# A change to a kernel

A Trainium2 kernel in raw Bass. Each change is traced through the code before it is run; then its result is given, and at the end why.

## The inputs

From the reference program:

~~~python
D_MODEL = 1024
BATCH = 1
SEQ = 256
DEPTH = 1
DEC_BATCH = 8
DEC_SEQ = 1
PAST_LEN = 2048
PAGE_SIZE = 128
D_RNN = D_MODEL
RNN_HEADS = 16
RNN_BLOCK = D_RNN // RNN_HEADS
CONV_W = 4
RG_C = 8.0
SSD_EXPAND = 2
D_INNER = SSD_EXPAND * D_MODEL
SSD_HEAD_DIM = 64
SSD_HEADS = D_INNER // SSD_HEAD_DIM
SSD_GROUPS = 4
HEADS_PER_GROUP = SSD_HEADS // SSD_GROUPS
D_STATE = 128
SSD_CONV_DIM = D_INNER + 2 * SSD_GROUPS * D_STATE
CHUNK = 128
N_EXPERTS = 32
TOP_K = 4
D_EXPERT = D_MODEL
SWIGLU_LIMIT = 7.0
SWIGLU_ALPHA = 1.702
EXPERT_BLOCK = 128
EPS = 1e-6
IN_SPLITS = (D_RNN,
             2 * D_RNN,
             2 * D_RNN + D_INNER,
             2 * D_RNN + D_INNER + SSD_CONV_DIM,
             2 * D_RNN + D_INNER + SSD_CONV_DIM + SSD_HEADS,
             2 * D_RNN + D_INNER + SSD_CONV_DIM + SSD_HEADS + D_MODEL)
N_IN = IN_SPLITS[-1] + D_MODEL
kernel_name = 'hybrid_rglru_ssd_moe_step'
~~~

The reference program's inputs, by name, type and shape:

~~~text
x_prompt: float32 [1, 256, 1024]
x_sample: float32 [8, 1, 1024]
state_lru_conv: float32 [1, 8, 3, 1024]
state_lru_h: float32 [1, 8, 1024]
state_ssd_conv: float32 [1, 8, 3, 3072]
state_ssd: float32 [1, 8, 32, 64, 128]
norm_mix: float32 [1, 1024]
w_in: float32 [1, 1024, 9248]
conv_lru_w: float32 [1, 4, 1024]
conv_lru_b: float32 [1, 1024]
w_rg: float32 [1, 16, 64, 64]
b_rg: float32 [1, 16, 64]
w_ig: float32 [1, 16, 64, 64]
b_ig: float32 [1, 16, 64]
lam: float32 [1, 1024]
w_proj_a: float32 [1, 1024, 1024]
conv_ssd_w: float32 [1, 4, 3072]
conv_ssd_b: float32 [1, 3072]
dt_bias: float32 [1, 32]
a_log: float32 [1, 32]
d_skip: float32 [1, 32]
ssd_norm: float32 [1, 2048]
w_proj_b: float32 [1, 2048, 1024]
w_out: float32 [1, 1024, 1024]
norm_ffn: float32 [1, 1024]
w_router: float32 [1, 1024, 32]
b_router: float32 [1, 32]
w_gate_up: float32 [1, 32, 1024, 2048]
b_gate_up: float32 [1, 32, 2048]
w_down: float32 [1, 32, 1024, 1024]
b_down: float32 [1, 32, 1024]
norm_final: float32 [1024]
~~~

## The kernel

This version passes the check below. Parts that the changes do not touch are left out, as marked.

~~~python
from contextlib import ExitStack
import concourse.bass as bass
from concourse import mybir
from concourse.alu_op_type import AluOpType as ALU
ACT = mybir.ActivationFunctionType
F32 = mybir.dt.float32
U32 = mybir.dt.uint32
I32 = mybir.dt.int32
AXX = mybir.AxisListType.X
P = 128
D = 1024
KT = D // P
TP = 256
TS = 8
NT = TP + TS
# ... lines 16 to 22 left out
E, TOPK, SLOTS = 32, 4, 64
MAXP = -(-NT // SLOTS)
EPS = 1e-6
# ... lines 26 to 28 left out
NCONV = 32
GATE, Z, GA, GB, NPLAIN = 0, 8, 24, 32, 40
# ... lines 31 to 33 left out
FILLED = sum(map(len, FILL))
SLOT = 2048
NSLOT = 12
BIG = 4 * SLOT
HALF = BIG // 2
PLACES = 5
PAIR = 2 * SLOTS
PAIRS = E // 2
UNITS = 6
# ... lines 43 to 46 left out
def build(nc, a):
    with ExitStack() as ctx:
        def sb(name, shape, dt=F32):
            return ctx.enter_context(nc.sbuf_tensor(name, shape, dt))
        def sem(name):
            return ctx.enter_context(nc.semaphore(name))
        ring = sb("ring", [P, NSLOT * SLOT])
        pc_t = sb("plain_conv", [P, (NPLAIN + NCONV) * NT])
        plain_t, conv_t = pc_t[:, 0:NPLAIN * NT], pc_t[:, NPLAIN * NT:(NPLAIN + NCONV) * NT]
        xT_t = sb("xT", [P, KT * NT])
        exn_t = sb("exn", [P, SLOT + KT * NT])
        ex_t, xnT_t = exn_t[:, 0:SLOT], exn_t[:, SLOT:SLOT + KT * NT]
        ident = sb("ident", [P, P])
        ones = sb("ones", [P, P])
        before = sb("before", [P, P])
# ... lines 62 to 71 left out
        xT, xnT = (v[:, :].rearrange("p (k n) -> p k n", n=NT) for v in (xT_t, xnT_t))
        ex = ex_t[0:HEADS, 0:P].rearrange("p (h c) -> p h c", c=P // HEADS)
        stream = [ring[:, s * SLOT:(s + 1) * SLOT] for s in range(NSLOT)]
        LOW = Z * NT + P
        unit = [ring[:, BIG:2 * BIG], conv_t[:, 0:BIG], ring[:, 2 * BIG:3 * BIG], ring[:, 0:BIG], plain_t[:, LOW:LOW + BIG]]
# ... lines 77 to 141 left out
        gates = exn_t[:, 3456:3552].rearrange("p (t e) -> p t e", t=3)
# ... lines 143 to 150 left out
        y_out = plain_t[:, D:2 * D]
        bias_rows = plain_t[:, D:2 * D]
        n_final = conv_t[:, 0:D]
# ... lines 154 to 159 stand in the diff
                size = 1
                for n in shape:
# ... lines 162 to 173 left out
        one_of = scratch(E + 2)
# ... lines 175 to 177 left out
        mark, gates_e = scratch(3, E), scratch(3, E)
        most, passes_f, passes = scratch(1), scratch(1), scratch(1).bitcast(I32)
        scratch = scratch_in(exn_t[:, 4096:4160], 64)
        steps_f, rstd_u, gate_sum, ssq_p = scratch(MAXP), scratch(3), scratch(3), scratch(3)
        ssq, ssq_h = scratch(3), scratch(3, 2)
        pg = rstd_t[:, 0:3 * P].rearrange("p (t w s) -> p t w s", t=3, w=2)
        pgt = rstd_t[:, 3 * P:3 * P + NT]
# ... lines 185 to 187 left out
        eps_col = small[:, 712:713]
        y_rms = rstd[:, 0, :]
        ROWS = (P, P, TS)
# ... lines 191 to 194 left out
        ps = [ctx.enter_context(nc.psum_tensor(f"bank{i}", [P, 512], F32)) for i in range(8)]
# ... lines 196 to 208 left out
        index = {name: n for n, (name, _) in enumerate(uses)}
# ... lines 210 to 213 left out
        filled, emptied = sem("psum_filled"), {"v": sem("psum_emptied_by_dve"), "s": sem("psum_emptied_by_act")}
# ... lines 215 to 219 left out
        def take_bank(eng, name):
            eng.wait_ge(filled, index[name] + 1)
            return bank(name)
        names = """a_ready y_half y_half_copied left_scaled out_left ac_stored acc2_emptied acc_emptied acc_ready bc_stored bias_loaded router_set branch_gated down_bias_loaded cdec_exp
            cdec_ready comb_emptied comb_filled conv_done conv_step da_exp dec_exp dec_in diag_ready
            dskip_loaded dskip_spread dt_exp dt_z ex_set fin_filled final_loaded fs_stored0 fs_stored1
            g1_ready ga_ready gated_ready gates_exp gates_in gates_loaded gates_set copy_ready u1_ready h_ready
# ... lines 227 to 234 stand in the diff
        st_loaded, st_stored = [sem(f"st_loaded{i}") for i in range(4)], [sem(f"st_stored{i}") for i in range(4)]
        place = [(2, 1), (0, 1), (1, 1), (0, 2), (2, 2), (3, 1), (1, 2), (0, 3)]
# ... lines 237 to 239 left out
        p_comb = [ps[6], ps[7], ps[4], ps[5]]
        p_u = [[ps[2], ps[6]], [ps[3], ps[7]], [ps[4], ps[5]]]
# ... lines 242 to 248 stand in the diff
        unit_landed = [sem(f"unit_landed{i}") for i in range(PLACES)]
        half_landed = [sem(f"half_landed{i}") for i in range(PLACES)]
        columns_landed = [sem(f"columns_landed{i}") for i in range(2)]
# ... lines 252 to 259 left out
        def mm(out, w, x, start, stop):
            return nc.tensor.matmul(out, w, x, start=start, stop=stop)
        block = ctx.enter_context(nc.Block())
        @block.sync
        def _(sp):
# ... lines 265 to 291 left out
            for col in W_COL:
                if col == W_COL[1]:
                    load_small()
                for s in range(4):
                    if free_at[s]:
                        sp.wait_ge(S["acc_ready"], free_at[s])
                    sp.dma_start(stream[s].rearrange("p (k c) -> p k c", k=KT),
                                 w_in[:, :, col + 256 * s:col + 256 * s + 256]).then_inc(landed[s], 16)
# ... lines 300 to 302 left out
            def unit_of(j, c):
                if c < 4:
                    return w_gu[2 * j + c // 2, 4 * P * (c % 2):4 * P * (c % 2) + 4 * P, :].rearrange("(p s) n -> p s n", s=4)
                return w_dn[2 * j + c - 4, :, :].rearrange("(p s) n -> p s n", s=8)
            def load_unit(j, c, n):
                sp.dma_start(unit[n], unit_of(j, c).rearrange("p s n -> p (s n)")).then_inc(unit_landed[n], 16)
            def load_half(j, c, n, h, landed):
# ... lines 310 to 315 stand in the diff
            for w, k in ((a["w_proj_a"], KT), (a["w_proj_b"], 2 * KT), (a["w_out"], KT)):
                width = SLOT // k
                wv = w[0].rearrange("(k p) c -> p k c", p=P)
                for c in range(D // width):
                    s = c % 4
                    sp.wait_ge(S["acc_ready"], free_at[s])
                    sp.dma_start(stream[s].rearrange("p (k c) -> p k c", k=k),
                                 wv[:, :, c * width:(c + 1) * width]).then_inc(landed[s], 16)
                    tiles += width // P
                    free_at[s] = tiles
                    if k == 2 * KT and c == 4:
                        sp.wait_ge(S["ysum_ready"], GROUPS + 1)
                        sp.wait_ge(S["yz_ready"], GROUPS + 1)
                        sp.wait_ge(filled, index["gb3"] + 1)
# ... lines 330 to 342 left out
            def load_pair(p, m, q, first=0, split=(), final=False):
                j = PLACES * m + q
                for c in range(first, UNITS):
                    n = (q + c) % PLACES
                    used = 2 * UNITS * PAIRS * p + 2 * UNITS * j + 2 * (c - PLACES)
                    if c in split or final and c == 3:
                        for h in range(2):
                            sp.wait_ge(S["w_used"], used + 1 + h)
                            second = half_landed[n]
                            load_half(j, c, n, h, second if h else unit_landed[n])
                        continue
                    sp.wait_ge(S["w_used"], used + 2)
                    if final and c >= 4:
                        load_half(j, c, n, 0, unit_landed[n])
                    else:
                        load_unit(j, c, n)
                if final:
                    for h in range(2):
# ... lines 361 to 367 stand in the diff
                with sp.Fori(1, PAIRS // PLACES) as m:
                    for q in range(PLACES):
# ... lines 370 to 373 left out
            n_passes = sp.value_load(passes[TS - 1:TS, 0:1], min_val=1, max_val=MAXP)
            with sp.If(n_passes > 1):
                with sp.Fori(1, n_passes) as p:
                    sp.wait_ge(S["w_used"], 2 * UNITS * PAIRS * p)
                    for c in range(3):
                        load_unit(0, c, c)
                    load_half(0, 3, 3, 0, unit_landed[3])
                    load_half(0, 3, 3, 1, half_landed[3])
# ... lines 382 to 395 stand in the diff
            nc.gpsimd.memset(ones[:, :], 1.0)
            link(nc.gpsimd.memset(ident[:, :], 0.0))
# ... lines 398 to 429 left out
            def spread(dst, c, g, landed):
                nc.gpsimd.dma_start(dst, ac_dram[HPG * g:HPG * g + HPG, CHUNK * c:CHUNK * c + CHUNK].unsqueeze(0)
                                    .to_broadcast([P, HPG, CHUNK])).then_inc(landed, 16)
            def load_bc(half):
                for g in range(GROUPS):
                    src = bc_dram[4 * half:4 * half + 4, :].rearrange("b (w g n) -> g b w n", w=2, g=GROUPS)[g]
                    nc.gpsimd.dma_start(bc[half][32 * g:32 * g + 32], src.unsqueeze(0).to_broadcast([32, 4, 2, NS])).then_inc(bc_landed[half], 16)
            def spread_m(i):
                spread(m_dec[i % 2], i // GROUPS, i % GROUPS, m_spread[i % 2])
# ... lines 439 to 441 left out
            pool.wait_ge(filled, index["ho"] + 1)
# ... lines 443 to 446 left out
            pool.wait_ge(S["smp_ready"], 1)
            pool.wait_ge(bc_landed[0], 64)
# ... lines 449 to 461 stand in the diff
                pool.wait_ge(filled, index[f"y{(i - 2) // GROUPS}{(i - 2) % GROUPS}"] + 1)
                spread_m(i)
# ... lines 464 to 475 left out
            pool.wait_ge(filled, index["y13"] + 1)
# ... lines 477 to 493 left out
                nc.gpsimd.tensor_scalar(rows_out[t][:, 0:512], rows_out[t][:, 0:512], ssq[:, t:t + 1], None, ALU.mult).then_inc(S["out_left"], 1)
        @block.scalar
        def _(act):
# ... lines 497 to 598 left out
            for h in range(2):
                half = lru[0][:, 4 * h:4 * h + 4, :]
# ... lines 601 to 656 left out
            first = 48 + FILLED
# ... lines 658 to 683 left out
            nc.scalar.activation(y_rms, b[:, 0:NT], ACT.Sqrt, bias=eps_col, scale=4.0 / 2048).then_inc(emptied["s"], 1)
# ... lines 685 to 688 left out
            act.dma_start(b_router, a["b_router"].to_broadcast([P, E])).then_inc(S["router_loaded"], 16)
            for n in range(4):
                act.dma_start(bias_rows[E * n:E * n + E, :], a["b_gate_up"][0][:, D * (n % 2):D * (n % 2) + D]).then_inc(S["bias_loaded"], 16)
            act.dma_start(n_ffn_x.rearrange("p (u s) -> p u s", u=2),
                          a["norm_ffn"][0].rearrange("(u p s) -> p u s", u=2, s=4)).then_inc(S["bias_loaded"], 16)
# ... lines 694 to 700 stand in the diff
                                     accum_out=ssq_h[0:ROWS[t], t, h:h + 1]).then_inc(S["usq_ready"], 1)
            def root_u(t):
                act.wait_ge(S["part_ready"], t + 1)
                act.wait_ge(S["usq_ready"], 4 + t)
                nc.scalar.activation(ssq[0:ROWS[t], t:t + 1], ssq_h[0:ROWS[t], t, 1:2], ACT.Sqrt, bias=ssq_p[0:ROWS[t], t:t + 1],
                                     scale=1.0 / D).then_inc(S["urms_ready"], 1)
# ... lines 707 to 711 left out
            for h in range(2):
                for t, n in enumerate(ROWS):
                    act.wait_ge(S["rstd_ready"], t + 1)
                    scaled = u_tok[t][0:n, 512 * h:512 * h + 512] if t < 2 else us[32 * h:32 * h + n, :]
                    nc.scalar.activation(scaled.rearrange("n (s p) -> n s p", s=4),
                                         p_u[t][h][0:n, :].rearrange("n (p s) -> n s p", s=4), ACT.Copy,
                                         scale=rstd_u[0:n, t:t + 1]).then_inc(S["u_taken"], 1)
# ... lines 719 to 723 left out
            def squash(m, gate):
                act.wait_ge(S["g1_ready"], m + 1)
                nc.scalar.activation(h_act, gate, ACT.Sigmoid, scale=1.702).then_inc(S["sg_ready"], 1)
            def take_hidden(m, to, bank=p_ht):
                act.wait_ge(S["ht_filled"], m + 1)
                nc.scalar.copy(to.rearrange("p c s -> p (c s)"), bank[:, :]).then_inc(S["ht_ready"], 1)
            act.wait_ge(S["bias_loaded"], 80)
            take_right(0, p_first[1])
            act.wait_ge(S["gates_in"], 3)
# ... lines 733 to 750 stand in the diff
                squash(2 * i + 1, g_last if final else p_gu[1][0][:, :])
                if final:
# ... lines 753 to 755 left out
                    nc.scalar.copy(y_out[:, 0:512], p_y_last[0][:, :]).then_inc(S["y_half_copied"], 1)
                    return
                def take_y(x):
                    act.wait_ge(S["w_used"], 2 * UNITS * i + 10 + 2 * x)
# ... lines 760 to 762 left out
                act.wait_ge(S["w_used"], 2 * UNITS * i + 10)
# ... lines 764 to 766 left out
                take_y(1).then_inc(S["y_copied"], 1)
            with act.Fori(0, n_passes) as p:
# ... lines 769 to 773 left out
                with act.Fori(0, (PAIRS - 4) // 4) as q:
                    for n in range(4):
# ... lines 776 to 800 stand in the diff
            def turn(out, src, k):
                return nc.tensor.transpose(out, src, ident[0:k, 0:k])
# ... lines 803 to 808 left out
            def turn_x(ks):
                for k in ks:
# ... lines 811 to 813 left out
                    ins.then_inc(filled, 1)
            turn_x(range(4))
            pe.wait_ge(S["vec_loaded"], 160)
            b = open_bank("vec")
            turn(b[:, 0:120], rows_a[0:120, :], 120)
            turn(b[:, 128:224], rows_b[0:96, :], 96).then_inc(filled, 1)
# ... lines 820 to 827 left out
            def in_tile(g, t):
# ... lines 829 to 831 left out
                first = isinstance(g, int) and g == t == 0
# ... lines 833 to 1003 left out
            for t in range(KT):
                project(12, KT, lambda k: plain[:, GA + k, :], 16, t, t + 1, ready=lambda k: (S["merged_ready"], k + 1))
                if t == 5:
                    pe.wait_ge(S["acc2_emptied"], KT + 4)
                    pe.wait_ge(S["router_set"], 2)
# ... lines 1009 to 1016 left out
            logits_of(range(4, KT)).then_inc(S["parts_filled"], 1)
            turn_u(1, 1, [3])
            pe.wait_ge(S["parts_taken"], 1)
            for t, n in enumerate(ROWS):
                ins = mm(p_logits[0:n, E * t:E * t + E], parts[:, P * t:P * t + n], one_of[:, 0:E], True, True)
            ins.then_inc(S["logits_filled"], 1)
            turn_u(2, 1, range(4))
            keep_busy(p_rank0, 2)
            pe.wait_ge(S["mark_ready"], 1)
            mm(p_rank0[:, 0:E], before[:, :], mark[:, 0, :], True, True).then_inc(S["rank0_filled"], 1)
# ... lines 1027 to 1033 stand in the diff
            mm(p_rank12[0:TS, E:2 * E], before[0:TS, 0:TS], mark[0:TS, 2, :], False, True).then_inc(S["rank12_filled"], 1)
            def gather(bank, ks, ts=range(3), ends=None):
                ends = ks[-1] if ends is None else ends
# ... lines 1037 to 1054 left out
            pe.wait_ge(S["u_taken"], 3)
            for t in range(3):
                pe.wait_ge(S["pick0_ready"], t + 1)
                ins = gather(p_early, range(2), [t])
            ins.then_inc(S["early_filled"], 1)
            gather_second()
            pe.wait_ge(S["passes_ready"], 1)
            n_passes = pe.value_load(passes[TS - 1:TS, 0:1], min_val=1, max_val=MAXP)
            pe.wait_ge(S["bias_loaded"], 80)
            pe.wait_ge(S["u_taken"], 6)
            def turn_hidden(m, bank=p_ht):
                pe.wait_ge(S["ha_ready"], m + 1)
                cols = h_act.rearrange("p (q t) -> p t q", t=4)
                for c in range(4):
                    ins = turn(bank[:, P * c:P * c + P], cols[:, c, :], P)
# ... lines 1070 to 1084 stand in the diff
                    n = (q + c) % PLACES
                    pe.wait_ge(unit_landed[n], 16 * (LAPS[n] * p + UNITS * m + q + (q + c) // PLACES + 1))
                    return unit[n]
                def half_arrived(slot, nth):
                    pe.wait_ge(half_landed[slot], 16 * (HALVES[slot] * p + nth))
# ... lines 1090 to 1095 left out
                def bias(x):
                    for n in range(4):
                        ins = mm(p_gu[x][n % 2][SLOTS * (n // 2):SLOTS * (n // 2) + SLOTS, :],
                           pick_e[E * n:E * n + E, x, :], e_bias[E * n:E * n + E, :], not (first and x == 0), False)
                    return ins
                def gate_up(x, k):
                    c, row = 2 * x + k // 4, k % 4
                    w = arrived(c)
                    if row == 2:
                        second_half(c)
                    cols = w[:, 2 * D * row:2 * D * row + 2 * D].rearrange("p (b q g t) -> p b g q t", b=2, g=2, t=4)
# ... lines 1107 to 1112 stand in the diff
                    return (ht_last if final and x else ht)[:, s % 4, SLOTS * (s // 4):SLOTS * (s // 4) + SLOTS]
# ... lines 1114 to 1119 stand in the diff
                            ins = mm(p_y[x][SLOTS * half:SLOTS * half + SLOTS, :], hidden(x, s),
                                     w[:, D * s + 512 * half:D * s + 512 * half + 512], s == 0, s == KT - 1)
                        if s % 4 == 3:
                            ins.then_inc(S["w_used"], 1)
                def down_both(rows, halves, landed_of):
                    w = [landed_of(x) for x in range(2)]
                    for half in halves:
                        for s in rows:
                            for x in range(2):
                                ins = mm(p_y_last[half][SLOTS * x:SLOTS * x + SLOTS, :], hidden(x, s),
                                         w[x][:, D * s + 512 * half:D * s + 512 * half + 512], s == 0, s == KT - 1)
# ... lines 1131 to 1137 stand in the diff
                    pe.wait_ge(S["y_copied"], i + 1)
                    pe.wait_ge(S["pgt_ready"], i + 1)
                    for c in range(KT):
                        combine(i, c)
                pe.wait_ge(S["pick_e_ready"], i + 1)
                if first:
                    pe.wait_ge(S["early_taken"], p + 1)
# ... lines 1145 to 1148 left out
                for k in range(KT):
                    if first and k == 2:
                        pe.wait_ge(S["xt_left"], i + 1)
                    if first and k == 4:
                        bias(0)
                        pe.wait_ge(S["xt_right"], i + 1)
# ... lines 1155 to 1181 stand in the diff
                            ins = turn(p_pg[:, P * t:P * t + n], pg[0:n, t].rearrange("p w s -> p (w s)"), n)
                        ins.then_inc(S["pg_filled"], 1)
                pe.wait_ge(S["ht_ready"], 2 * i + 1)
                if not final:
# ... lines 1186 to 1196 left out
                    gather(p_xt[1], RIGHT, range(2))
                    gather_samples(p_xt)
# ... lines 1199 to 1221 stand in the diff
                    pe.wait_ge(S["pick_ready"], PAIRS * p)
                    pe.wait_ge(S["y_copied"], PAIRS * p + 1)
                    gather(p_early, range(2)).then_inc(S["early_filled"], 1)
# ... lines 1225 to 1227 left out
                    pair(p, 0, q)
                with pe.Fori(1, PAIRS // PLACES) as m:
# ... lines 1230 to 1235 stand in the diff
            V = nc.vector
            def done(name, ins):
                ins.then_inc(S[name], 1)
# ... lines 1239 to 1241 left out
            dve.wait_ge(S["ssq0_set"], 1)
# ... lines 1243 to 1247 left out
            dve.wait_ge(S["sq0_ready"], 1)
# ... lines 1249 to 1254 left out
            done("vec_set", V.tensor_copy(vec[:, 0:56], b[:, 168:224]))
# ... lines 1256 to 1357 left out
            done("wdec_in", V.tensor_tensor(wdec[:, 1, :], wdec[:, 0, :], last[:, 1, :], ALU.add))
# ... lines 1359 to 1381 left out
                done("st_done", V.scalar_tensor_tensor(out=s_i, in0=s_i, scalar=da_s[:, i:i + 1], in1=o_i, op0=ALU.mult, op1=ALU.add))
# ... lines 1383 to 1393 left out
            for h in range(2):
                dve.wait_ge(S["sqrt_done"], h + 1)
                half = lru[0][:, 4 * h:4 * h + 4, :]
# ... lines 1397 to 1508 left out
                done("early_taken", V.tensor_tensor(xt[:, 0:2, :], p_early[:, 0:PAIR * 2].rearrange("p (k s) -> p k s", k=2),
                                                    n_ffn_x[:, 0:2].unsqueeze(2).to_broadcast([P, 2, PAIR]), ALU.mult))
# ... lines 1511 to 1515 left out
                done("pick_e_ready", V.tensor_copy(pick_e, one_of[:, bass.ds(2 * j, 2)].unsqueeze(2).to_broadcast([P, 2, SLOTS])))
# ... lines 1517 to 1525 left out
            done("router_set", V.tensor_tensor(w_router, w_router, n_ffn.unsqueeze(2).to_broadcast([P, KT, E]), ALU.mult))
# ... lines 1527 to 1540 left out
                        done("part_ready", V.tensor_scalar(ssq_p[0:n, w:w + 1], ssq_h[0:n, w, 0:1], 1.0 / D, EPS, ALU.mult, ALU.add))
# ... lines 1542 to 1558 left out
                done("pick0_ready", V.tensor_tensor(pick[:, t], slot_no[:, 0:SLOTS].unsqueeze(1).to_broadcast([P, 2, SLOTS]),
                                                    slot_of[:, t, 0:2].unsqueeze(2).to_broadcast([P, 2, SLOTS]), ALU.is_equal))
            dve.wait_ge(S["parts_filled"], 1)
            done("parts_taken", V.tensor_copy(parts, p_parts[:, 0:NT]))
# ... lines 1563 to 1569 left out
            dve.wait_ge(S["rank0_filled"], 1)
            link(place_tokens(0, p_rank0[:, 0:E]))
            pick_first(0)
            dve.wait_ge(S["rank12_filled"], 1)
# ... lines 1574 to 1580 left out
            link(V.tensor_scalar(steps_f[0:TS], slot_no[0:TS, 0:MAXP * SLOTS:SLOTS], most[0:TS], None, ALU.is_le))
            link(V.tensor_reduce(passes_f[0:TS], steps_f[0:TS], AXX, ALU.add))
# ... lines 1583 to 1591 stand in the diff
            for t, n in enumerate(ROWS):
                ins = V.tensor_tensor_reduce(tmp_g[0:n, t, :], gates[0:n, t, :], mark[0:n, t, :], 1.0, 0.0, ALU.mult, ALU.add, gate_sum[0:n, t:t + 1])
            link(ins)
# ... lines 1595 to 1600 stand in the diff
                dve.wait_ge(S["comb_filled"], KT * i + c + 1)
                done("comb_emptied", V.tensor_tensor(xT[:, c, :], xT[:, c, :], p_comb[c % 4][:, 0:NT], ALU.add))
            def swiglu(i, x, last=False):
                m = 2 * i + x
                dve.wait_ge(S["w_used"], 2 * UNITS * i + 4 * (x + 1))
                gate, up = p_gu[x][0][:, :], p_gu[x][1][:, :]
                V.tensor_scalar(g_last if last else gate, gate, 7.0, None, ALU.min).then_inc(S["g1_ready"], 1)
                V.tensor_scalar(u_last if last else up, up, 7.0, -7.0, ALU.min, ALU.max).then_inc(S["u1_ready"], 1)
                dve.wait_ge(S["g1_ready"], m + 1)
                dve.wait_ge(S["u1_ready"], m + 1)
                if last:
                    V.scalar_tensor_tensor(out=u_last, in0=u_last, scalar=1.0, in1=g_last, op0=ALU.add, op1=ALU.mult).then_inc(S["ug_ready"], 1)
                    dve.wait_ge(S["ug_ready"], m + 1)
                    dve.wait_ge(S["sg_ready"], m + 1)
                    V.tensor_tensor(h_act, u_last, h_act, ALU.mult).then_inc(S["ha_ready"], 1)
                    return
                dve.wait_ge(S["sg_ready"], m + 1)
                V.tensor_tensor(h_act, gate, h_act, ALU.mult).then_inc(S["ug_ready"], 1)
                dve.wait_ge(S["ug_ready"], m + 1)
                V.scalar_tensor_tensor(out=h_act, in0=up, scalar=1.0, in1=h_act, op0=ALU.add, op1=ALU.mult).then_inc(S["ha_ready"], 1)
            n_passes = dve.value_load(passes[TS - 1:TS, 0:1], min_val=1, max_val=MAXP)
# ... lines 1622 to 1634 stand in the diff
                        swiglu(i, 0)
                    swiglu(i, 1, final)
                    pick_experts(0 if final else j + 1)
                    if final:
                        dve.wait_ge(S["w_used"], 2 * UNITS * i + 2 * UNITS)
                        done("y_copied", V.tensor_copy(y_out[:, 512:D], p_y_last[1][:, :]))
                        return
# ... lines 1642 to 1647 left out
                    work(j)
                with dve.Fori(0, (PAIRS - 4) // 4) as q:
# ... lines 1650 to 1669 stand in the diff
        'w_gate_up', 'b_gate_up', 'w_down', 'b_down', 'norm_final']
_CONV = 3072
# ... lines 1672 to 1689 left out
~~~

## The check

Each version is built for the chip and then run in the instruction-level simulator with its race detector on. The run must end, and the outputs must be finite and agree with the reference within bounds. A version can fail by a data race, a semaphore race, a deadlock, NaN or inf, wrong values, a read of memory that it has not written, or a refusal by the build. The simulator fills memory that was never written with NaN and refuses most reads of bytes that still belong to an earlier tile.

## Change 1, to the kernel above

~~~diff
--- before.py
+++ after.py
@@ -154,6 +154,9 @@
         squares = conv_t[:, D:4 * D].rearrange("p (t d) -> p t d", t=3)
         g_last, u_last = conv_t[:, D:D + 512], conv_t[:, D + 512:2 * D]
         rows_out = [u_tok[0], u_tok[1], plain_t[:, 0:D]]
+        QUARTER = D // 4
+        n_final_s, rows_s, squares_s = [conv_t[:, 4 * D + QUARTER * n:4 * D + QUARTER * n + QUARTER] for n in range(3)]
+        same_row = before
         def scratch_in(view, end):
             at = [0]
             def scratch(*shape):
@@ -227,8 +230,8 @@
             ha_ready heads_loaded hist_loaded hist_stored hl_stored ht_filled ht_ready ident_set lam_abs lam_exp
             m_ready mark_ready merged_ready out_ready outer_ready passes_ready pg_filled pg_ready pgt_ready
             pick_e_ready pick_ready rms_ready router_loaded sg_ready silu_done smp_ready sqrt_done
-            sq0_ready ssq0_set st_done u_ready u_filled u_taken usq_ready part_ready urms_ready rstd_ready second_used ug_ready vec_loaded vec_set w_used wdec_exp wdec_in logits_filled rank0_filled rank12_filled early_filled early_taken
-            pick0_ready last_left parts_filled parts_taken
+            sq0_ready ssq0_set st_done u_ready u_filled u_taken usq_ready part_ready urms_ready rstd_ready half_used ug_ready vec_loaded vec_set w_used wdec_exp wdec_in logits_filled rank0_filled rank12_filled early_filled early_taken
+            pick0_ready total_filled parts_filled parts_taken
             x_var x_diag xs_back xs_out xn_ready xt_filled xt_left xt_right xw_ready y_copied y_final y_step y_stored ys_back ys_out
             ysq_ready ysum_ready ypair_ready yr_ready yz_ready z_silu""".split()
         S = {name: sem(name) for name in names}
@@ -242,7 +245,7 @@
         u_junk = [[v[:, 512 * h:512 * h + 512] for h in range(2)] for v in rows_out]
         p_parts, p_logits, p_rank0, p_rank12, p_early = ps[5], ps[0], ps[1], ps[2], ps[0]
         p_first, p_xt, p_y, p_ht, p_pg = ps[3:5], ps[0:2], ps[4:6], ps[6], ps[7]
-        p_rows = [ps[4:6], [ps[7], ps[2]], [ps[3], ps[6]]]
+        p_rows, p_sample, p_total = [ps[4:6], [ps[7], ps[2]]], ps[3], ps[6]
         p_y_last, p_ht_last = ps[0:2], ps[1]
         p_gu = [ps[0:2], ps[2:4]]
         landed = [sem(f"stream_landed{i}") for i in range(4)]
@@ -310,6 +313,8 @@
                 rows = 2 if c < 4 else 4
                 sp.dma_start(unit[n][:, HALF * h:HALF * h + HALF],
                              unit_of(j, c)[:, rows * h:rows * h + rows, :].rearrange("p s n -> p (s n)")).then_inc(landed, 16)
+            def load_rows(j, c, n, r0, r1, landed):
+                sp.dma_start(unit[n][:, D * r0:D * r1], unit_of(j, c)[:, r0:r1, :].rearrange("p s n -> p (s n)")).then_inc(landed, 16)
             def load_columns(j, c, n, h, landed):
                 dst = unit[n][:, HALF:BIG].rearrange("p (s n) -> p s n", s=4)
                 sp.dma_start(dst[:, :, 512 * h:512 * h + 512], unit_of(j, c)[:, 4:8, 512 * h:512 * h + 512]).then_inc(landed, 16)
@@ -361,7 +366,12 @@
                         for c in (4, 5):
                             load_columns(j, c, (q + c) % PLACES, h, columns_landed[h])
             def load_pairs(p):
-                load_pair(p, 0, 0, first=5, split=(5,))
+                sp.wait_ge(S["half_used"], 2 * p + 1)
+                load_rows(0, 5, 0, 0, 2, unit_landed[0])
+                sp.wait_ge(S["w_used"], 2 * UNITS * PAIRS * p + 1)
+                load_rows(0, 5, 0, 2, 4, columns_landed[0])
+                sp.wait_ge(S["w_used"], 2 * UNITS * PAIRS * p + 2)
+                load_rows(0, 5, 0, 4, 8, half_landed[0])
                 load_pair(p, 0, 1, split=range(5))
                 for q in range(2, PLACES):
                     load_pair(p, 0, q)
@@ -382,14 +392,19 @@
                     for h in range(2):
                         load_half(0, 4, 4, h, half_landed[4] if h else unit_landed[4])
                     load_pairs(p)
-            sp.wait_ge(S["second_used"], n_passes)
+            sp.wait_ge(S["half_used"], 2 * n_passes)
             sp.dma_start(n_final, a["norm_final"].rearrange("(o d) -> o d", o=1).to_broadcast([P, D])).then_inc(S["final_loaded"], 16)
-            for t in range(3):
+            for g in range(4):
+                sp.dma_start(n_final_s[32 * g:32 * g + TS, :], a["norm_final"][QUARTER * g:QUARTER * g + QUARTER].rearrange("(o d) -> o d", o=1)
+                             .to_broadcast([TS, QUARTER])).then_inc(S["final_loaded"], 16)
+            for t in range(2):
                 sp.wait_ge(S["out_ready"], t + 1)
-                sp.wait_ge(*((S["out_left"], t + 1) if t < 2 else (S["last_left"], 1)))
-                dst = a["out_1"][:, 0, :] if t == 2 else a["out_0"][0, P * t:P * t + P, :]
-                sp.dma_start(dst, rows_out[t][0:ROWS[t], :]).then_inc(S["y_stored"], 16)
-            sp.wait_ge(S["y_stored"], 48)
+                sp.wait_ge(S["out_left"], t + 1)
+                sp.dma_start(a["out_0"][0, P * t:P * t + P, :], rows_out[t]).then_inc(S["y_stored"], 16)
+            sp.wait_ge(S["out_ready"], 3)
+            for g in range(4):
+                sp.dma_start(a["out_1"][:, 0, QUARTER * g:QUARTER * g + QUARTER], rows_s[32 * g:32 * g + TS, :]).then_inc(S["y_stored"], 16)
+            sp.wait_ge(S["y_stored"], 96)
         @block.gpsimd
         def _(pool):
             link = linker(pool, pool_step)
@@ -449,13 +464,12 @@
             outer_product(0)
             pool.wait_ge(filled, index["ig7"] + 1)
             load_state(0)
+            pool.wait_ge(filled, index["fs2"] + 1)
+            spread_m(1)
             pool.wait_ge(filled, index["hl"] + 1)
             pool.wait_ge(S["gated_ready"], 1)
             load_state(1)
             spread_c(0)
-            pool.wait_ge(filled, index["fs2"] + 1)
-            spread_m(1)
-            pool.wait_ge(filled, index["fs3"] + 1)
             spread_c(1)
             store_state(0)
             for i in range(2, 2 * GROUPS):
@@ -694,7 +708,8 @@
             act.wait_ge(S["branch_gated"], 1)
             act.dma_start(w_router, a["w_router"][0].rearrange("(k p) e -> p k e", p=P)).then_inc(S["router_loaded"], 16)
             act.wait_ge(S["router_set"], 1)
-            act.dma_start(y_out[0:E, :], a["b_down"][0]).then_inc(S["down_bias_loaded"], 16)
+            for g in range(4):
+                act.dma_start(y_out[E * g:E * g + E, :], a["b_down"][0]).then_inc(S["down_bias_loaded"], 16)
             def square_u(t, h):
                 act.wait_ge(S["u_filled"], 3 * h + t + 1)
                 nc.scalar.activation(u_junk[t][h][0:ROWS[t], :], p_u[t][h][0:ROWS[t], :], ACT.Square,
@@ -733,18 +748,17 @@
             for t, n in enumerate(ROWS):
                 ins = nc.scalar.activation(gates[0:n, t, :], gates[0:n, t, :], ACT.Exp)
             ins.then_inc(S["gates_exp"], 1)
-            act.wait_ge(S["comb_emptied"], 2)
-            act.wait_ge(S["down_bias_loaded"], 16)
+            act.wait_ge(S["down_bias_loaded"], 64)
             nc.scalar.copy(y_out[:, 0:1], y_out[:, 0:1]).then_inc(S["y_copied"], 1)
             act.wait_ge(S["passes_ready"], 1)
             n_passes = act.value_load(passes[TS - 1:TS, 0:1], min_val=1, max_val=MAXP)
             def take_pair(p, j, final=False, first=False):
                 i = PAIRS * p + j
+                squash(2 * i, p_gu[0][0][:, :])
                 if first:
                     with act.If(p < 1):
                         act.wait_ge(S["pg_filled"], 1)
-                        nc.scalar.copy(pgt[0:E, :], p_pg[0:E, 0:NT]).then_inc(S["pgt_ready"], 1)
-                squash(2 * i, p_gu[0][0][:, :])
+                        nc.scalar.copy(pgt, p_pg[:, 0:NT]).then_inc(S["pgt_ready"], 1)
                 take_hidden(2 * i, ht)
                 act.wait_ge(S["pg_filled"], i + 2)
                 nc.scalar.copy(pgt, p_pg[:, 0:NT]).then_inc(S["pgt_ready"], 1)
@@ -776,25 +790,24 @@
                         take_pair(p, 4 * q + 3 + n)
                 take_pair(p, PAIRS - 1, final=True)
             def square_rows(t, h):
-                n = ROWS[t]
-                act.wait_ge(S["fin_filled"], 6 * n_passes + (3 * h + t))
-                nc.scalar.activation(squares[0:n, t, 512 * h:512 * h + 512], p_rows[t][h][0:n, :],
-                                     ACT.Square, accum_out=ssq_h[0:n, t, h:h + 1]).then_inc(S["usq_ready"], 1)
+                act.wait_ge(S["fin_filled"], 5 * n_passes + 3 * h + t)
+                nc.scalar.activation(squares[:, t, 512 * h:512 * h + 512], p_rows[t][h][:, :],
+                                     ACT.Square, accum_out=ssq_h[:, t, h:h + 1]).then_inc(S["usq_ready"], 1)
             def root_rows(t):
-                n = ROWS[t]
                 act.wait_ge(S["part_ready"], 4 + t)
                 act.wait_ge(S["usq_ready"], 10 + t)
-                nc.scalar.activation(ssq[0:n, t:t + 1], ssq_h[0:n, t, 1:2], ACT.Sqrt, bias=ssq_p[0:n, t:t + 1],
+                nc.scalar.activation(ssq[:, t:t + 1], ssq_h[:, t, 1:2], ACT.Sqrt, bias=ssq_p[:, t:t + 1],
                                      scale=1.0 / D).then_inc(S["urms_ready"], 1)
-            for t in range(3):
+            for t in range(2):
                 square_rows(t, 0)
-            for t in range(3):
+            act.wait_ge(S["fin_filled"], 5 * n_passes + 2)
+            nc.scalar.activation(squares_s[0:96 + TS, :], p_sample[0:96 + TS, 0:QUARTER], ACT.Square,
+                                 accum_out=ssq_h[0:96 + TS, 2, 0:1]).then_inc(S["usq_ready"], 1)
+            for t in range(2):
                 square_rows(t, 1)
                 root_rows(t)
-            act.wait_ge(S["rstd_ready"], 6)
-            act.wait_ge(S["left_scaled"], 3)
-            nc.scalar.activation(rows_out[2][0:TS, 0:512], rows_out[2][0:TS, 0:512], ACT.Copy,
-                                 scale=ssq[0:TS, 2:3]).then_inc(S["last_left"], 1)
+            act.wait_ge(S["total_filled"], 1)
+            nc.scalar.activation(ssq[:, 2:3], p_total[:, 0:1], ACT.Sqrt, bias=eps_col, scale=1.0 / D).then_inc(S["urms_ready"], 1)
         @block.tensor
         def _(pe):
             pe.wait_ge(S["ident_set"], 1)
@@ -1027,7 +1040,7 @@
             pe.wait_ge(S["u_taken"], 2)
             keep_busy(p_first[0], 2)
             pe.wait_ge(S["mark_ready"], 2)
-            mm(p_rank12[:, 0:E], ones[:, :], mark[:, 0, :], True, False).then_inc(S["fin_filled"], 5)
+            mm(p_rank12[:, 0:E], ones[:, :], mark[:, 0, :], True, False).then_inc(S["fin_filled"], 4)
             mm(p_rank12[:, 0:E], before[:, :], mark[:, 1, :], False, True)
             mm(p_rank12[0:TS, E:2 * E], ones[:, 0:TS], mark[:, 0, :], True, False)
             mm(p_rank12[0:TS, E:2 * E], ones[:, 0:TS], mark[:, 1, :], False, False)
@@ -1070,15 +1083,29 @@
                 ins.then_inc(S["ht_filled"], 1)
             def combine(i, c):
                 if c == 0 or c >= 4:
-                    pe.wait_ge(S["comb_emptied"], KT * i + (c - 1 if c else 2))
+                    pe.wait_ge(S["comb_emptied"], KT * i + (c - 2 if c else 1))
                 mm(p_comb[c % 4][:, 0:NT], y_out[:, P * c:P * c + P], pgt, True, True).then_inc(S["comb_filled"], 1)
+            def add_biases(i, cs):
+                pe.wait_ge(S["y_copied"], i + 1)
+                pe.wait_ge(S["pgt_ready"], i + 1)
+                for c in cs:
+                    g = c % 4
+                    if c == 0 or c >= 4:
+                        pe.wait_ge(S["comb_emptied"], KT * i + (c - 2 if c else 1))
+                    mm(p_comb[g][:, 0:NT], y_out[E * g:E * g + E, P * c:P * c + P], pgt[E * g:E * g + E, :], True, True).then_inc(S["comb_filled"], 1)
             def turn_rest(t, h):
-                n = ROWS[t]
                 for c in range(4):
-                    mm(p_rows[t][h][0:n, P * c:P * c + P], xT[:, 4 * h + c, P * t:P * t + n], ident[:, :], c == 0, False)
+                    mm(p_rows[t][h][:, P * c:P * c + P], xT[:, 4 * h + c, P * t:P * t + P], ident[:, :], c == 0, False)
+            def turn_samples():
+                for c in range(2):
+                    for g in range(4):
+                        mm(p_sample[32 * g:32 * g + TS, P * c:P * c + P], xT[:, 2 * g + c, TP:NT], ident[:, :], c == 0, False)
             def add_last(t, h):
-                n = ROWS[t]
-                mm(p_rows[t][h][0:n, :], pgt[:, P * t:P * t + n], y_out[:, 512 * h:512 * h + 512], False, True).then_inc(S["fin_filled"], 1)
+                mm(p_rows[t][h][:, :], pgt[:, P * t:P * t + P], y_out[:, 512 * h:512 * h + 512], False, True).then_inc(S["fin_filled"], 1)
+            def add_samples():
+                for g in range(4):
+                    ins = mm(p_sample[32 * g:32 * g + TS, 0:QUARTER], pgt[:, TP:NT], y_out[:, QUARTER * g:QUARTER * g + QUARTER], False, True)
+                ins.then_inc(S["fin_filled"], 1)
             def pair(p, m, q, final=False, first=False):
                 i = PAIRS * p + PLACES * m + q
                 def arrived(c):
@@ -1107,6 +1134,8 @@
                     for n in range(4):
                         ins = mm(p_gu[x][n // 2][SLOTS * (n % 2):SLOTS * (n % 2) + SLOTS, :].rearrange("s (q t) -> s q t", t=4),
                                  xt[:, k, SLOTS * x:SLOTS * x + SLOTS], cols[:, n // 2, n % 2], first and x == k == 0, k == KT - 1)
+                    if first and x == k == 0:
+                        ins.then_inc(S["half_used"], 1)
                     if k % 2:
                         ins.then_inc(S["w_used"], 1)
                 def hidden(x, s):
@@ -1114,6 +1143,8 @@
                 def down(x, rows):
                     w = arrived(4 + x)
                     for s in rows:
+                        if first and x and s == 2:
+                            pe.wait_ge(columns_landed[0], 48 * p + 16)
                         if s == 4:
                             second_half(4 + x)
                         for half in range(2):
@@ -1131,7 +1162,7 @@
                     return ins
                 def columns_of(half):
                     def landed_of(x):
-                        pe.wait_ge(columns_landed[half], 32 * p + 32)
+                        pe.wait_ge(columns_landed[half], (48 - 16 * half) * (p + 1))
                         return unit[(q + 4 + x) % PLACES]
                     return landed_of
                 def combine_all():
@@ -1155,27 +1186,28 @@
                     gate_up(0, k)
                     if first and k == 1:
                         gather(p_first[1], RIGHT).then_inc(S["xt_filled"], 1)
-                    if first and k == 3:
+                    if k == 3 and not first:
+                        combine_all()
+                ins = bias(1)
+                if final:
+                    ins.then_inc(S["half_used"], 1)
+                for k in range(KT):
+                    gate_up(1, k)
+                    if first and k == 1:
                         with pe.If(p < 1):
                             pe.wait_ge(S["gates_set"], 3)
                             for t, n in enumerate(ROWS):
-                                ins = turn(p_pg[0:E, P * t:P * t + n], gates_e[0:n, t, :], n)
+                                for g in range(4):
+                                    ins = mm(p_pg[E * g:E * g + E, P * t:P * t + n], gates_e[0:n, t, :], ident[0:n, 0:n], t == 0, t == 2)
                             ins.then_inc(S["pg_filled"], 1)
-                    if k == 3 and not first:
-                        combine_all()
-                if final:
-                    pe.wait_ge(S["comb_emptied"], KT * i + KT + 2)
-                    for half in range(2):
-                        turn_rest(0, half)
-                ins = bias(1)
-                if final:
-                    ins.then_inc(S["second_used"], 1)
-                for k in range(KT):
-                    gate_up(1, k)
+                    if first and k in (2, 3):
+                        with pe.If(p < 1):
+                            add_biases(i, range(4 * k - 8, 4 * k - 4))
                     if first and k == 3:
-                        combine_all()
+                        with pe.If(p > 0):
+                            combine_all()
                     if k == (4 if first else 3):
-                        pe.wait_ge(S["comb_emptied"], KT * i + KT + 2)
+                        pe.wait_ge(S["comb_emptied"], KT * i + KT + 1)
                         turn_hidden(2 * i)
                         pe.wait_ge(S["pg_ready"], i + 1)
                         for t, n in enumerate(ROWS):
@@ -1199,23 +1231,25 @@
                     pe.wait_ge(S["ht_ready"], 2 * i + 2)
                     down(1, range(KT))
                     return
+                for half in range(2):
+                    turn_rest(0, half)
                 pe.wait_ge(S["pgt_ready"], i + 2)
                 turn_rest(1, 0)
+                turn_hidden(2 * i + 1, p_ht_last)
                 pe.wait_ge(S["g1_ready"], 2 * i + 2)
                 turn_rest(1, 1)
                 pe.wait_ge(S["u1_ready"], 2 * i + 2)
-                turn_rest(2, 0)
-                turn_hidden(2 * i + 1, p_ht_last)
-                turn_rest(2, 1)
+                turn_samples()
                 pe.wait_ge(S["ht_ready"], 2 * i + 2)
                 down_both(range(4), range(2), lambda x: arrived(4 + x))
                 down_both(range(4, KT), [0], columns_of(0)).then_inc(S["y_half"], 1)
                 down_both(range(4, KT), [1], columns_of(1)).then_inc(S["w_used"], 4)
                 pe.wait_ge(S["y_half_copied"], p + 1)
-                for t in range(3):
+                for t in range(2):
                     add_last(t, 0)
                 pe.wait_ge(S["y_copied"], i + 2)
-                for t in range(3):
+                add_samples()
+                for t in range(2):
                     add_last(t, 1)
             with pe.Fori(0, n_passes) as p:
                 with pe.If(p > 0):
@@ -1230,6 +1264,11 @@
                     for q in range(PLACES):
                         pair(p, m, q)
                 pair(p, PAIRS // PLACES, 0, final=True)
+            pe.wait_ge(S["router_set"], 3)
+            pe.wait_ge(S["usq_ready"], 9)
+            for g in range(4):
+                ins = mm(p_total[:, 0:1], same_row[32 * g:32 * g + TS, :], ssq_h[32 * g:32 * g + TS, 2, 0:1], g == 0, g == 3)
+            ins.then_inc(S["total_filled"], 1)
         @block.vector
         def _(dve):
             link = linker(dve, dve_step)
@@ -1583,9 +1622,6 @@
             done("passes_ready", V.tensor_copy(passes[0:TS], passes_f[0:TS]))
             take_early(0)
             take_second(0)
-            V.memset(y_out[E:2 * E, :], 0.0)
-            done("comb_emptied", V.memset(y_out[SLOTS:P, :], 0.0))
-            done("comb_emptied", V.memset(pgt, 0.0))
             for t, n in enumerate(ROWS):
                 done("gates_in", V.tensor_scalar(gates[0:n, t, :], logits[0:n, t, 0:E], top[0:n, t, 0:1], None, ALU.subtract))
             dve.wait_ge(S["gates_exp"], 1)
@@ -1595,6 +1631,7 @@
             for t, n in enumerate(ROWS):
                 ins = V.reciprocal(gate_sum[0:n, t:t + 1], gate_sum[0:n, t:t + 1])
             link(ins)
+            done("comb_emptied", V.memset(gates[:, 0, :], 0.0))
             for t, n in enumerate(ROWS):
                 done("gates_set", V.tensor_scalar(gates_e[0:n, t, :], tmp_g[0:n, t, :], gate_sum[0:n, t:t + 1], None, ALU.mult))
             def accumulate(i, c):
@@ -1622,13 +1659,13 @@
             with dve.Fori(0, n_passes) as p:
                 def work(j, final=False, first=False):
                     i = PAIRS * p + j
+                    if first:
+                        swiglu(i, 0)
                     dve.wait_ge(S["pg_filled"], i + 1)
                     done("pg_ready", V.tensor_tensor(pg, pick, gates_e[:, :, bass.ds(2 * j, 2)].unsqueeze(3).to_broadcast([P, 3, 2, SLOTS]), ALU.mult))
                     dve.wait_ge(S["xt_filled"], 2 * i + 2)
                     dve.wait_ge(S["pg_ready"], i + 1)
                     pick_tokens(p + 1 if final else p, 0 if final else j + 1)
-                    if first:
-                        swiglu(i, 0)
                     for c in range(KT):
                         accumulate(i, c)
                     if not first:
@@ -1650,20 +1687,23 @@
                     for n in range(4):
                         work(4 * q + 3 + n)
                 work(PAIRS - 1, True)
-            def scale_rows(n_done, t):
-                n = ROWS[t]
-                dve.wait_ge(S["urms_ready"], 4 + n_done)
-                done("rstd_ready", V.reciprocal(ssq[0:n, t:t + 1], ssq[0:n, t:t + 1]))
-                dve.wait_ge(S["rstd_ready"], 4 + n_done)
-                done("out_ready", V.scalar_tensor_tensor(out=rows_out[t][0:n, 512:D], in0=p_rows[t][1][0:n, :], scalar=ssq[0:n, t:t + 1],
-                                                         in1=n_final[0:n, 512:D], op0=ALU.mult, op1=ALU.mult))
-            dve.wait_ge(S["final_loaded"], 16)
-            for t, n in enumerate(ROWS):
+            def scale_rows(t):
+                dve.wait_ge(S["urms_ready"], 4 + t)
+                done("rstd_ready", V.reciprocal(ssq[:, t:t + 1], ssq[:, t:t + 1]))
+                dve.wait_ge(S["rstd_ready"], 4 + t)
+            done("router_set", V.tensor_copy(same_row.rearrange("p (g e) -> p g e", g=4), one_of[:, 0:E].unsqueeze(1).to_broadcast([P, 4, E])))
+            dve.wait_ge(S["final_loaded"], 80)
+            for t in range(2):
                 dve.wait_ge(S["usq_ready"], 7 + t)
-                done("part_ready", V.tensor_scalar(ssq_p[0:n, t:t + 1], ssq_h[0:n, t, 0:1], 1.0 / D, EPS, ALU.mult, ALU.add))
-                done("left_scaled", V.tensor_tensor(rows_out[t][0:n, 0:512], p_rows[t][0][0:n, :], n_final[0:n, 0:512], ALU.mult))
-            for t in range(3):
-                scale_rows(t, t)
+                done("part_ready", V.tensor_scalar(ssq_p[:, t:t + 1], ssq_h[:, t, 0:1], 1.0 / D, EPS, ALU.mult, ALU.add))
+                done("left_scaled", V.tensor_tensor(rows_out[t][:, 0:512], p_rows[t][0][:, :], n_final[:, 0:512], ALU.mult))
+            for t in range(2):
+                scale_rows(t)
+                done("out_ready", V.scalar_tensor_tensor(out=rows_out[t][:, 512:D], in0=p_rows[t][1][:, :], scalar=ssq[:, t:t + 1],
+                                                         in1=n_final[:, 512:D], op0=ALU.mult, op1=ALU.mult))
+            scale_rows(2)
+            done("out_ready", V.scalar_tensor_tensor(out=rows_s[0:96 + TS, :], in0=p_sample[0:96 + TS, 0:QUARTER], scalar=ssq[0:96 + TS, 2:3],
+                                                     in1=n_final_s[0:96 + TS, :], op0=ALU.mult, op1=ALU.mult))
 _INS = ['x_prompt', 'x_sample', 'state_lru_conv', 'state_lru_h', 'state_ssd_conv', 'state_ssd', 'norm_mix', 'w_in',
         'conv_lru_w', 'conv_lru_b', 'w_rg', 'b_rg', 'w_ig', 'b_ig', 'lam', 'w_proj_a', 'conv_ssd_w', 'conv_ssd_b',
         'dt_bias', 'a_log', 'd_skip', 'ssd_norm', 'w_proj_b', 'w_out', 'norm_ffn', 'w_router', 'b_router',
~~~

### Trace

1. Hunks in order.
 - Views: `n_final_s, rows_s, squares_s` at conv_t columns 4096, 4352, 4608 (256 each); `same_row = before`.
 - Names: `half_used` and `total_filled` replace `second_used` and `last_left`.
 - Banks: `p_rows` loses its third row; `p_sample` = ps[3], `p_total` = ps[6].
 - SP: `load_rows`; `load_pairs` loads unit c=5 in three parts; final loads and stores change.
 - Pool: `fs2`/`spread_m(1)` move up; the `fs3` wait goes.
 - ACT: four `b_down` copies; the `comb_emptied` wait goes; `squash` moves; sample rows get their own square and root.
 - PE: `fin_filled` starts at 4; `add_biases`, `turn_samples`, `add_samples`, `p_total`; moved turns.
 - DVE: y_out/pgt memsets go, a gates memset comes; swiglu moves up; row scaling changes.

2. Is each part of unit[0] free before `load_rows`? In the first pair, `gate_up(0,k)` reads columns 4096·0 through 2048·k..2048·k+2047. `half_used` rises after k=0, freeing 0..2047, where rows 0:2 of D=1024 go. `w_used` 192p+1 follows k=1 and frees 2048..4095 for rows 2:4. `w_used` 192p+2 follows k=3 and frees 4096..8191 for rows 4:8. The skill's TensorE page says matmuls complete in program order, so an increment on the last of four is enough.

3. Do the landings match the waits? `down(1, ...)` takes `arrived(5)` for rows 0-1, `columns_landed[0]` at 48p+16 before s=2, and `second_half` before s=4. Each pass adds 16+32=48 to `columns_landed[0]` and 32 to `columns_landed[1]`; `(48 - 16 * half) * (p + 1)` gives 48(p+1) and 32(p+1). Can final-pair loads meet the 48p+16 wait? SP issues those only after later `w_used` values, which PE posts after passing it. Closed.

4. `half_used`: +1 at `x == k == 0` of the first pair, +1 on the final `bias(1)`, which returns `ins`. Two per pass, so 2p+1 and 2·n_passes are both right. The final pair has q=0, so unit[1] (conv_t 0..8191) holds c=1, read only in `gate_up(0, 4..7)`, before `bias(1)`. The loads of `n_final` and `n_final_s` cannot overtake those reads.

5. `comb_emptied` loses two increments and gains one (`V.memset(gates[:, 0, :], 0.0)`). First pair: c=0 waits 1; c=4 waits 2, meaning c=0 accumulated; c=7 waits 5, meaning c=3. The full wait is KT·i+9. The gates memset follows `link(ins)` after the reads of gates, so it destroys nothing needed.

6. With memsets gone, who writes y_out and pgt rows 32..127? Four DMAs fill `y_out[E*g:E*g+E]`; ACT waits 64, then posts `y_copied`. `p_pg` gets four 32-row outputs, and ACT copies all 128 rows. With t outermost, `t == 0` clears each quadrant's bits, later t overwrite other columns, so no group loses a sum. Does the DMA overwrite unread `bias_rows`, the same bytes? It waits `router_set` 1; the lines reading bias_rows are left out, so rows 32..127 are not proven from print, although row 0..31 used that same wait.

7. `add_biases` multiplies y_out rows 32g by pgt rows 32g with g = c % 4, giving one expert bias product per column block. Different row tiles go to different banks 6, 7, 4, 5; c and c+4 share a row tile. Bank 7 is also `p_pg`, protected by `pgt_ready`.

8. Deadlock in the first pair, p=0? DVE swiglu(0) needs `w_used` 4 after `gate_up(0,7)`, and ACT's moved `squash`. PE continues to `gate_up(1,1)`, posts `pg_filled` 1; ACT copies and posts `pgt_ready` 1; PE runs c=0..3 and then c=4..7. DVE has `xt_filled` 2 from the earlier gathers and accumulates. `turn_hidden` needs `ha_ready` 1, already possible. For p>0, `combine_all` stands at k=3 with the same producers. A middle pair is unchanged except the offset. No cycle.

9. Final pair banks: rows 0 use ps[4:6] after the full `comb_emptied` wait in `gate_up(1)`. ps[7] waits `pgt_ready` i+2, ps[2] `g1_ready`, ps[3] `u1_ready`. `turn_samples` starts at c=0 per quadrant and writes columns 128..255 with clear bits. `add_samples` accumulates after both y halves are copied. Chunk 2g+c matches quarter g.

10. `fin_filled`: 4+5(n-1)+1 = 5n for the first row, then 5n+1, samples 5n+2, right halves 5n+3 and 5n+4. ACT waits agree. `usq_ready` runs 7,8 (left), 9 (sample), 10,11 (right); root, DVE and PE waits agree. `urms_ready` reaches 4,5,6. Stores total 6·16=96; `final_loaded` is 16+64=80.

11. ACT and DVE read partitions 0..103 of p_sample, where only 8 per quadrant are new. Is the rest unwritten? ps[3] held the final up-projection on all 128 partitions; the Trainium skill says `first_mm` clears bits, not data. The gaps in `n_final_s` hold landed expert weights, so all inputs there are finite. Their outputs are not stored.

12. `same_row`: `before` was last read before `rank12_filled`, which DVE waited on. `one_of` must be one at p%32==e, as the logits matmul and `pick_e` use suggests; its writer is left out. Then `p_total` row 32g+r sums all four quarters, and other rows yield zero, so the root is of eps, not zero. PE waits `router_set` 3 and `usq_ready` 9. `same_row.rearrange` acts on a tensor handle; the model's indexing examples permit a rearranged tensor.

13. The four `p_total` matmuls use K=8 at partitions 0, 32, 64, 96, accumulating into the same column of ps[6]. Is this safe? The skill's PSUM page warns that different row tiles into one bank × quadrant can run together and, at 1-2 columns, give silently wrong sums on silicon. Nothing separates these four. This is a real hardware hazard. In an instruction-level simulator, one engine's matmuls performed in order give the right sum; whether its detector models row-tile overlap is not shown.

14. Pool: `spread_m(1)` now precedes `hl` and `gated_ready`, and `spread_c(1)` no longer waits `fs3`. `filled` is ordered by `index`; if fs2 and fs3 precede hl, the hl wait covers both. The `uses` list and the aliases of m_dec are left out, so this stays open, without a printed fault.

15. Weighing: the loads, counts, banks and partition groups close. Residual risks are the row tiles in `p_total`, the unseen bias_rows reader and the Pool reorder. The riskiest access with a closing line is the 104-partition read of p_sample, closed by the full up-projection write to ps[3]. The forecast is a pass, with a PSUM or memory race as the leading alternative.

Verdict before the run: it passes the check (chance of passing: 68 in 100).

### Result

The version failed with a data race.

~~~text
PsumBankConflict: PSUM bank conflict (core 0): PE WRITE(bank6) and the earlier PE WRITE(bank6) both use PSUM bank 6, partitions 0-31, and nothing orders them: the earlier instruction is PE instruction #3568 and engine PE is only synchronized with PE instructions through #3565. PSUM collision: two Tensor Engine matmuls from different row tiles (stationary operands at SBUF partitions 0 and 32, tiling mode 32x128) write the same PSUM bank quadrant (partitions 0-127 and 0-127) without ordering. The PE array runs different row tiles of one tiling mode concurrently; on trn2 this is NRT error 1004 (PSUM_COLLISION) at 4 or more fp32 columns per matmul and silently wrong sums at 1-2 columns.
Prior Instruction I-6176 :  PE Matmult wait:S[usq_ready]>=9 out=[dt.float32@bank6_set:[[512, 128], [1, 1]]] in=[dt.float32@exn_set+4117:[[4160, 8], [1, 1]], dt.float32@before_set:[[128, 8], [1, 128]]] start_tensor_calc=True stop_tensor_calc=False tile_size=(32, 128) tile_position=(0, 0) 
Current Instruction I-6177 :  PE Matmult out=[dt.float32@bank6_set:[[512, 128], [1, 1]]] in=[dt.float32@exn_set+137237:[[4160, 8], [1, 1]], dt.float32@before_set+4096:[[128, 8], [1, 128]]] start_tensor_calc=False stop_tensor_calc=False tile_size=(32, 128) tile_position=(32, 0) 
~~~

## Trying a fix

Step 13: `p_total` is bank6; I-6176 and I-6177 are its `g` 0 and 1 matmuls, row tiles 0 and 32. One matmul over partitions 0-103 supplies the sum without row tiles; stopping there avoids the 24 rows of `ssq_h` that the sample square leaves unwritten.

~~~diff
--- before.py
+++ after.py
@@ -1267,7 +1267,5 @@
             pe.wait_ge(S["router_set"], 3)
             pe.wait_ge(S["usq_ready"], 9)
-            for g in range(4):
-                ins = mm(p_total[:, 0:1], same_row[32 * g:32 * g + TS, :], ssq_h[32 * g:32 * g + TS, 2, 0:1], g == 0, g == 3)
-            ins.then_inc(S["total_filled"], 1)
+            mm(p_total[:, 0:1], same_row[0:96 + TS, :], ssq_h[0:96 + TS, 2, 0:1], True, True).then_inc(S["total_filled"], 1)
         @block.vector
         def _(dve):
~~~

One instruction cannot collide with itself, and `total_filled` still rises once. The new risk is the gap rows of `ssq_h`: the ACT square writes all 104, from finite up-projection values, and the zeros of `same_row` should remove them from the sample rows. Rows that sum gaps stay finite and are not stored. The unseen writer of `one_of` and a fault in the final scaling, which the stopped run may have hidden, remain; a pass is likely. Chance of passing: 83 in 100.

The patched version passed the check.

The run confirms that one matmul removes the conflict and that the outputs agree; the patch was not run on a chip. It cures the fault, adds no wait and keeps the row-group split, giving up only the four 8-row contractions. That the gap rows drop out still rests on the left-out writer of `one_of`. No other printed place needs it: `add_biases` gives each row tile its own bank, and in `bias` the row tiles that share a bank write different quadrants.

## Why change 1 failed

Queue order does not order the PSUM writes of different row tiles of one tiling mode in one bank and quadrant, so software must; the page that step 13 cites and the message both say so. Before the change these squares needed no cross-partition sum: each sample row's squares were summed within its own partition. A run on a chip would be wrong too: at one column, both sources give silently wrong sums, without error 1004.

The trace in hindsight. Step 13 quoted the correct hazard and then set it aside: "one engine's matmuls performed in order give the right sum". It left open whether the detector models row-tile overlap, and step 15 forecast a pass all the same. Step 13 had itself found that "Nothing separates these four"; the error was to let the sum expected in the simulator outweigh that.

The code printed everything needed: 32g slices as both operands, one output column, one bank, and no wait inside the loop. The check runs with a race detector, and a collision that nothing orders is a data race. Step 13 should therefore have become the forecast, instead of a residual risk under a forecast of a pass.

Step 7 applied the right test to `add_biases`: the row tiles g go to different `p_comb` banks. The same test fails on `p_total`. The doubts in steps 6 and 14 are not what the message reports, and the patched version passed with those lines unchanged.

To carry over. When matmuls of one tiling mode use different row tiles, as with operands that start at partitions 0, 32, 64 and 96, check that no two row tiles write the same PSUM bank and quadrant without a wait or an explicit drain that orders them. Accumulation flags and queue order do not make a bank and quadrant shared by different row tiles of one tiling mode safe.
